# A change to a kernel

A Trainium2 kernel in raw Bass. Each change is traced through the code before it is run; then its result is given, and at the end why.

## The inputs

From the reference program:

~~~python
D_MODEL = 2048
BATCH = 1
SEQ = 256
DEPTH = 1
DEC_BATCH = 8
DEC_SEQ = 1
PAST_LEN = 1024
PAGE_SIZE = 128
M_HEADS = 4
M_DK = 256
M_DV = 256
M_CHUNK = 64
A_HEADS = 16
A_KV_HEADS = 4
A_HEAD_DIM = 64
A_GROUP = A_HEADS // A_KV_HEADS
WINDOW = 128
A_BLOCK = WINDOW
M_QK_W = M_HEADS * M_DK
M_V_W = M_HEADS * M_DV
A_Q_W = A_HEADS * A_HEAD_DIM
A_KV_W = A_KV_HEADS * A_HEAD_DIM
SPLIT_SIZES = (M_QK_W, M_QK_W, M_V_W, M_V_W, M_HEADS, M_HEADS, A_Q_W, A_KV_W, A_KV_W)
IN_COLS = 2 * M_QK_W + 2 * M_V_W + 2 * M_HEADS + A_Q_W + 2 * A_KV_W
MIX_WIDTH = M_V_W + A_Q_W
N_GROUPS = 4
EXPERTS_PER_GROUP = 8
N_EXPERTS = N_GROUPS * EXPERTS_PER_GROUP
TOP_K = 2
D_EXPERT = 512
MOE_BLOCK = 128
PLE_DIM = 256
EPS = 1e-6
kernel_name = 'hymba_mlstm_swa_hmoe_step'
_drawn_inputs = setup_inputs
def setup_inputs(seed: int = 0) -> dict:
    key = jax.random.key(seed)
    ks = jax.random.split(key, 32)
    f32 = jnp.float32
    def nrm(k, shape, scale):
        return jax.random.normal(k, shape, f32) * scale
    D = D_MODEL
    return {
        'x_prompt': nrm(ks[0], (BATCH, SEQ, D), 1.0),
        'x_sample': nrm(ks[1], (DEC_BATCH, DEC_SEQ, D), 1.0),
        'p_prompt': nrm(ks[2], (DEPTH, BATCH, SEQ, PLE_DIM), 1.0),
        'p_sample': nrm(ks[3], (DEPTH, DEC_BATCH, DEC_SEQ, PLE_DIM), 1.0),
        'state_mlstm_C': nrm(ks[4], (DEPTH, DEC_BATCH, M_HEADS, M_DV, M_DK), 0.1),
        'state_mlstm_n': nrm(ks[5], (DEPTH, DEC_BATCH, M_HEADS, M_DK), 0.5),
        'state_mlstm_m': nrm(ks[6], (DEPTH, DEC_BATCH, M_HEADS), 1.0),
        'state_swa_k': nrm(ks[7], (DEPTH, DEC_BATCH, WINDOW, A_KV_HEADS, A_HEAD_DIM), 1.0),
        'state_swa_v': nrm(ks[8], (DEPTH, DEC_BATCH, WINDOW, A_KV_HEADS, A_HEAD_DIM), 1.0),
        'g_mix': 1.0 + nrm(ks[9], (DEPTH, D), 0.05),
        'w_in': nrm(ks[10], (DEPTH, D, IN_COLS), D ** -0.5),
        'b_igate': nrm(ks[11], (DEPTH, M_HEADS), 0.1),
        'b_fgate': 3.0 + 3.0 * jax.random.uniform(ks[12], (DEPTH, M_HEADS), f32),
        'g_mh': 1.0 + nrm(ks[13], (DEPTH, M_V_W), 0.05),
        'attn_sinks': nrm(ks[14], (DEPTH, A_HEADS), 0.5),
        'w_out': nrm(ks[15], (DEPTH, MIX_WIDTH, D), MIX_WIDTH ** -0.5),
        'g_ffn': 1.0 + nrm(ks[16], (DEPTH, D), 0.05),
        'w_router_g': nrm(ks[17], (DEPTH, D, N_GROUPS), D ** -0.5),
        'b_router_g': nrm(ks[18], (DEPTH, N_GROUPS), 0.01),
        'w_router_e': nrm(ks[19], (DEPTH, D, N_EXPERTS), D ** -0.5),
        'b_router_e': nrm(ks[20], (DEPTH, N_EXPERTS), 0.01),
        'w_gate': nrm(ks[21], (DEPTH, N_EXPERTS, D, D_EXPERT), D ** -0.5),
        'w_up': nrm(ks[22], (DEPTH, N_EXPERTS, D, D_EXPERT), D ** -0.5),
        'w_down': nrm(ks[23], (DEPTH, N_EXPERTS, D_EXPERT, D), D_EXPERT ** -0.5),
        'g_ple': 1.0 + nrm(ks[24], (DEPTH, D), 0.05),
        'w_ple_gate': nrm(ks[25], (DEPTH, D, D), D ** -0.5),
        'w_ple_proj': nrm(ks[26], (DEPTH, PLE_DIM, D), PLE_DIM ** -0.5),
        'g_final': 1.0 + nrm(ks[27], (D,), 0.05),
    }
def setup_inputs(seed=0):
    import zlib
    import numpy as np
    out = dict(_drawn_inputs(seed))
    spreads = {}
    factors = {'attn_sinks': 4.213, 'b_router_g': 3.329, 'b_router_e': 3.255, 'g_ple': 6.6}
    for name, (base, spread) in spreads.items():
        noise = np.random.default_rng([zlib.crc32(name.encode()), seed]).standard_normal(out[name].shape)
        drawn = base * np.exp(spread * noise) if base else spread * noise
        out[name] = __import__('jax').numpy.asarray(drawn.astype(out[name].dtype))
    for name, factor in factors.items():
        out[name] = (out[name] * factor).astype(out[name].dtype)
    return out
~~~

## The kernel

This version passes the check below. Parts that the changes do not touch are left out, as marked.

~~~python
from collections import namedtuple
from contextlib import ExitStack
import numpy as np
import concourse.bass as bass
from concourse import mybir
F32 = mybir.dt.float32
F32R = mybir.dt.float32r
I32 = mybir.dt.int32
ALU = mybir.AluOpType
ACT = mybir.ActivationFunctionType
AX = mybir.AxisListType.X
P = 128
D = 2048
KD = D // P
SEQ, NS = 256, 8
NT = SEQ + NS
TILES = ((0, P), (P, P), (SEQ, NS))
MH, DK = 4, 256
AH, KV, HD = 16, 4, 64
WIN = 128
NG, NE, EPG = 4, 32, 8
DE = 512
PLE = 256
EPS = 1e-6
A_GROUPS = 3
X_GROUPS = 6
O_GROUPS = 4
GW = 512
CK = 4
NCH = KD // CK
SLOTS = 32
PASSES = -(-NT // SLOTS)
RAW = 6
LEAD = 6
SPL = 3
EK = 8
EI = 2
ECH = 3 * EI
C_SLOTS = 3
EXTRA = 2
PLE_FIRST = 4
FULL = 8
LATE = NE - FULL
BLOCKS = D // GW
CW = 256
CK2 = CW // P
# ... lines 47 to 53 stand in the diff
AQ0, AK0, AV0 = 0, 8, 10
MQ0, MK0, MV0, MO0 = 12, 20, 28, 36
NPT = 44
C_MQ, C_GATES, C_AQ = 0, 4096, 4104
GROUP_TILES = (AQ0, AQ0 + 4, AK0, MK0, MK0 + 4, MV0, MV0 + 4, MQ0, MQ0 + 4, MO0, MO0 + 4)
Group = namedtuple("Group", "weights col k0 k1 banks")
class Counted:
    def __init__(self, sem):
        self.sem, self.n = sem, 0
    def inc(self, ins, by=1):
        ins.then_inc(self.sem, by)
        self.n += by
        return self.n
def chain(engine, counted):
    def link(ins):
        engine.wait_ge(counted.sem, counted.inc(ins))
    return link
class Core:
    def __init__(self, nc, ctx, groups):
        self.nc, self.ctx = nc, ctx
        self.ps = ctx.enter_context(nc.psum_tensor("ps", [P, 8, 512], F32))
        self.act_chain = Counted(self.sem("act_chain"))
        self.dve_chain = Counted(self.sem("dve_chain"))
        self.pool_chain = Counted(self.sem("pool_chain"))
        self.raw_landed = [self.sem(f"raw_landed{i}") for i in range(NCH)]
        self.raw_free = self.sem("raw_free")
        self.proj_done = self.sem("proj_done")
        self.copied = {"A": self.sem("proj_copied_act"), "V": self.sem("proj_copied_dve")}
        self.groups = groups
        self.chunks = [(g, c, c == (G.k1 - G.k0) // CK - 1) for g, G in enumerate(groups)
                       for c in range((G.k1 - G.k0) // CK)]
        self.first_chunk = [self.chunks.index((g, 0, (G.k1 - G.k0) // CK == 1)) for g, G in enumerate(groups)]
    def sem(self, name, ctx=None):
        return (ctx or self.ctx).enter_context(self.nc.semaphore(name))
    def sb(self, name, shape, dt=F32, ctx=None):
# ... lines 89 to 102 left out
    nc, ps = core.nc, core.ps
# ... lines 104 to 125 left out
def act_banks(core, act, g, dst, func=ACT.Copy):
# ... lines 127 to 134 left out
            core.nc.vector.tensor_copy(dst(j), core.ps[:, j, 0:NT]).then_inc(core.copied["V"], 1)
def mix_project(core, w, hT, mixT, pT, m, ctx):
    nc, ps = core.nc, core.ps
    S = lambda name, shape, dt=F32: core.sb(name, shape, dt, ctx)
# ... lines 139 to 145 left out
    gates = S("gates", [MH, 2, NT])
# ... lines 147 to 161 left out
    core.first_spent = range(min(x.num for x in q.values()), max(x.num for x in q.values()) + 1)
    first, after = 0, core.first_chunk[A_GROUPS]
    with nc.Block() as block:
        @block.gpsimd
        def _(pool):
# ... lines 167 to 172 left out
            pool.sem_inc(q["n_consts"], 1)
            link(nc.gpsimd.memset(wg8[:], 0.0))
            link(nc.gpsimd.memset(core.ones[:], 1.0))
            pool.sem_inc(q["n_ones"], 1)
# ... lines 177 to 179 left out
            pool.sem_inc(q["n_zero"], 1)
# ... lines 181 to 185 left out
            pool.sem_inc(q["n_gate_fold"], 1)
            link(nc.gpsimd.affine_select(out=core.upper[:], in_=core.ones[:], compare_op=ALU.is_gt,
# ... lines 188 to 191 left out
            pool.sem_inc(q["m_causal"], 1)
        @block.sync
        def _(sp):
# ... lines 195 to 204 left out
            for n in range(NCH, after + NCH):
# ... lines 206 to 214 left out
                if n == NCH + 5:
                    sp.wait_ge(q["m_amax"], 16)
                    sp.dma_start(amax_wide[:].rearrange("p h t -> p (h t)"),
                                 core.amax_rows.rearrange("(o h) t -> o (h t)", o=1).to_broadcast([P, MH * SEQ])
                                 ).then_inc(q["m_amax"], 16)
        @block.tensor
        def _(pe):
# ... lines 222 to 259 left out
            nc.tensor.matmul(ps[:, 6, 0:64], core.ones[0:NS, :], diag[:].rearrange("p a b h -> p (a b h)"),
# ... lines 261 to 303 left out
        def _(dve):
# ... lines 305 to 325 left out
            for t in range(3):
                ins = V.tensor_scalar(r_rows[:, t, :], core.ones[:], r[:, t:t + 1], None, ALU.mult)
# ... lines 328 to 336 left out
                V.tensor_tensor(pT[:, GROUP_TILES[0] + j, :], ps[:, j, 0:NT], r_wide[:], ALU.mult).then_inc(core.copied["V"], 1)
            dve.wait_ge(q["gates_done"], 1)
            for b in range(2):
                own = slice(32 * b, 32 * b + MH)
                link(V.tensor_copy(gates[:, b, :], ps[own, 6, 0:NT]))
            dve.wait_ge(q["m_small"], 48)
            link(V.tensor_scalar(t1[:], gates[:, 1, :], bf[:], -1.0, ALU.add, ALU.mult))
# ... lines 344 to 347 left out
            link(V.tensor_scalar(t1[:], gates[:, 0, :], bi[:], None, ALU.add))
            link(V.tensor_tensor_scan(fsum[:], core.ones[0:MH, 0:1].to_broadcast([MH, SEQ]), lf[:, 0:SEQ], 0.0, ALU.mult, ALU.add))
# ... lines 350 to 370 left out
            eye = core.ident[0:NS, 0:NS].rearrange("p (b o) -> p b o", o=1).to_broadcast([NS, NS, MH])
            for i, row in enumerate((6, 7)):
                link(V.tensor_tensor(diag[:, i], eye, sg[:, row, :].rearrange("p (o h) -> p o h", o=1).to_broadcast([NS, NS, MH]),
                                     ALU.mult))
            dve.sem_inc(q["m_diag"], 1)
# ... lines 376 to 385 left out
def attention(core, w, out, hT, pT, mixT, ctx):
    nc, ps = core.nc, core.ps
    S = lambda name, shape, dt=F32: core.sb(name, shape, dt, ctx)
# ... lines 389 to 402 left out
    first, after = core.first_chunk[A_GROUPS], core.first_chunk[A_GROUPS + X_GROUPS]
# ... lines 404 to 409 left out
    core.spent = range(min(x.num for x in q.values()), max(x.num for x in q.values()) + 1)
    def span(b):
        return 128 * (b + 1)
    with nc.Block() as block:
        @block.gpsimd
        def _(pool):
# ... lines 416 to 420 left out
            link(nc.gpsimd.affine_select(out=mask[:], in_=mask[:], compare_op=ALU.is_gt, fill=-BIG,
# ... lines 422 to 424 left out
            pool.sem_inc(q["a_const"], 1)
        @block.sync
        def _(sp):
            sp.dma_start(sinks[:], w["attn_sinks"].to_broadcast([P, AH])).then_inc(q["a_sinks"], 16)
# ... lines 429 to 586 left out
        def _(dve):
# ... lines 588 to 603 left out
            for u in range(8):
# ... lines 605 to 609 left out
                msk = mask[:, 256 - span(b):256].rearrange("p (o c) -> p o c", o=1).to_broadcast([P, 2, span(b)])
# ... lines 611 to 615 left out
                link(nc.vector.tensor_reduce(m[:, 0, :], s, AX, ALU.max))
# ... lines 617 to 622 left out
                nc.vector.tensor_tensor(s, s, m[:, 5, :].rearrange("p (i o) -> p i o", o=1).to_broadcast([P, 4, span(b)]),
# ... lines 624 to 629 left out
            sink = sink_rows[:].to_broadcast([P, NS])
            by_row = lambda row, n: st[:, row, :].rearrange("p (b o) -> p b o", o=1).to_broadcast([P, NS, n])
            link(nc.vector.tensor_reduce(st[:, 0, :], scores, AX, ALU.max))
# ... lines 633 to 636 left out
            link(nc.vector.tensor_reduce(st[:, 3, :], sprob, AX, ALU.add))
# ... lines 638 to 640 left out
            twice = lambda x: x.rearrange("p b (o d) -> p b o d", o=1).to_broadcast([P, NS, 2, HD])
# ... lines 642 to 649 left out
def mlstm(core, w, out, hT, pT, mixT, m, ctx):
    nc, ps = core.nc, core.ps
    S = lambda name, shape, dt=F32: core.sb(name, shape, dt, ctx)
# ... lines 653 to 670 left out
    core.last_spent = range(min(x.num for x in q.values()), max(x.num for x in q.values()) + 1)
    first_group = A_GROUPS + X_GROUPS
    first, after = core.first_chunk[first_group], core.first_chunk[first_group + 2 + O_GROUPS]
# ... lines 674 to 676 left out
    with nc.Block() as block:
        @block.gpsimd
        def _(pool):
# ... lines 680 to 682 left out
            pool.sem_inc(q["m_ones"], 1)
            wide = lambda i: sg[:, i, :].rearrange("p (h o) -> p h o", o=1).to_broadcast([NS, MH, DK])
# ... lines 685 to 691 left out
            pool.sem_inc(q["m_nrec"], 1)
            nc.gpsimd.tensor_tensor(n0[:], kk, qq, ALU.mult).then_inc(q["m_nq"], 1)
        @block.sync
        def _(sp):
            def spread(b):
                src = core.kq_rows[b:b + 1, :].to_broadcast([P, 2 * MH * DK])
# ... lines 698 to 733 left out
        def _(pe):
# ... lines 735 to 794 left out
            nc.tensor.matmul(ps[:, 5, 480:512], core.ones[0:NS, :], diag[:].rearrange("p b h -> p (b h)"),
# ... lines 796 to 812 left out
            for v in range(2):
                last = nc.tensor.matmul(ps[:, 4, 480:512], core.ones[:], v4[:, v], start=(v == 0), stop=(v == 1))
# ... lines 815 to 817 left out
        def _(act):
            link = chain(act, core.act_chain)
            def copy_rows(n):
# ... lines 821 to 826 left out
                elif tile == MK0:
# ... lines 828 to 870 left out
        def _(dve):
# ... lines 872 to 931 left out
            link(V.tensor_reduce(sg[:, 9, :], n0[:], AX, ALU.add))
# ... lines 933 to 935 left out
            eye = core.ident[0:NS, 0:NS].rearrange("p (b o) -> p b o", o=1).to_broadcast([NS, NS, MH])
            V.tensor_tensor(diag[:], eye, sg[:, 9, :].rearrange("p (o h) -> p o h", o=1).to_broadcast([NS, NS, MH]),
# ... lines 938 to 955 left out
            dve.sem_inc(q["m_hh"], 1)
# ... lines 957 to 976 left out
            link(V.tensor_tensor(num[:], num[:], core.gcols[:, 16:24].rearrange("p (j o) -> p j o", o=1).to_broadcast([P, 8, NS]),
# ... lines 978 to 980 left out
def dispatch_sems(core):
    names = ("chunk_used rank_moved hot_ready pick_step picked x_gathered flag_ready "
# ... lines 983 to 985 left out
def one_hot(core, dve, rt, shared, rank):
    return core.nc.vector.tensor_tensor(rt["hot"][:], rt["slot"][:].rearrange("p (o s) -> p o s", o=1).to_broadcast([P, 6, SLOTS]),
                                 rank.rearrange("p (m o) -> p m o", o=1).to_broadcast([P, 6, SLOTS]), ALU.is_equal)
def pick_slots(core, dve, rt, shared, ix, column):
    V = core.nc.vector
    V.tensor_tensor(rt["both"][:], rt["hot"][:], rt["pick_r"][:, :, column].to_broadcast([P, 6, SLOTS]), ALU.mult
                    ).then_inc(shared["pick_step"], 1)
    dve.wait_ge(shared["pick_step"], ix + 1)
    V.tensor_tensor(rt["mine"][:], rt["both"][:, 0:3, :], rt["both"][:, 3:6, :], ALU.add).then_inc(shared["picked"], 1)
def gather_slots(core, pe, rt, shared, ix):
    nc, ps = core.nc, core.ps
    pe.wait_ge(shared["picked"], ix + 1)
    pe.sem_inc(shared["pe_tick"], 1)
    for t, (_, n) in enumerate(TILES):
        for a in range(4):
            last = nc.tensor.matmul(ps[a * SLOTS:(a + 1) * SLOTS, 2, :], rt["mine"][0:n, t, :],
                                    core.x_res[0:n, t, a * GW:(a + 1) * GW], start=(t == 0), stop=(t == 2))
    last.then_inc(shared["x_gathered"], 1)
# ... lines 1004 to 1006 left out
def x_copy(core, dve, rt, shared, ix):
    dve.wait_ge(shared["x_turned"], ix + 2)
    gain = rt["gain"][:].rearrange("p i (k o) -> p k i o", o=1).to_broadcast([P, EK, EI, SLOTS])
# ... lines 1010 to 1012 left out
def choose_rows(core, dve, rt, shared, j, first):
    V, acc = core.nc.vector, core.acc
    V.tensor_tensor(acc["both"].rearrange("p m (q s) -> p m q s", q=4),
                    rt["hot"][:].rearrange("p m (o s) -> p m o s", o=1).to_broadcast([P, 6, 4, SLOTS]),
                    rt["pick_w"][:, :, first].rearrange("p m (q o) -> p m q o", o=1).to_broadcast([P, 6, 4, SLOTS]), ALU.mult
                    ).then_inc(shared["sel_step"], 1)
    dve.wait_ge(shared["sel_step"], j + 1)
    V.tensor_tensor(acc["mine"], acc["both"][:, 0:3, :], acc["both"][:, 3:6, :], ALU.add).then_inc(shared["sel_ready"], 1)
def rows_turn(core, pe, shared, j):
    nc, ps, mine = core.nc, core.ps, core.acc["mine"]
# ... lines 1023 to 1032 left out
    nc, ps, acc = core.nc, core.ps, core.acc
# ... lines 1034 to 1040 left out
    V, ps, acc = core.nc.vector, core.ps, core.acc
# ... lines 1042 to 1047 left out
    nc, ps = core.nc, core.ps
# ... lines 1049 to 1059 left out
    nc, ps, mine = core.nc, core.ps, core.acc["mine"]
# ... lines 1061 to 1082 left out
    nc, ps = core.nc, core.ps
# ... lines 1084 to 1094 left out
def route(core, w, out, part, mixT, space, rt, shared, ctx):
    nc, ps = core.nc, core.ps
    S = lambda name, shape, dt=F32: core.sb(name, shape, dt, ctx)
# ... lines 1098 to 1107 left out
    both, before = S("both", [P, 4, NE]), S("before", [P, 3, NE])
# ... lines 1109 to 1111 left out
    valid = S("valid", [P, 1])
# ... lines 1113 to 1115 left out
    names = ("r_xT r_added r_ss r_wr_landed r_wr r_br r_pin r_wp r_const r_squared r_turned r_taken r_taken1 r_logits "
             "r_l_copied r_folded r_mean r_root r_in1 r_in2 r_exp1 r_exp2 "
             "r_rank r_before r_counted r_ranked r_state r_c r_nT r_n r_cstored").split()
# ... lines 1119 to 1126 left out
    def pool(pool):
        link = chain(pool, core.pool_chain)
# ... lines 1129 to 1134 left out
        link(G.tensor_tensor(wr, wr, core.gcols[:, 24:40].rearrange("p (k o) -> p k o", o=1).to_broadcast([P, KD, WIDE]),
                             ALU.mult))
        pool.sem_inc(q["r_wr"], 1)
        for k in range(8, KD):
            G.tensor_tensor(part[:, k, :], part[:, k, :], oT[:, k, :], ALU.add).then_inc(q["r_added"], 1)
        link(G.memset(both[:, 3, :], 0.0))
        link(G.iota(down4[:], pattern=[[-1, NG]], base=NG, channel_multiplier=0, allow_small_or_imprecise_dtypes=True))
        link(G.iota(down32[:], pattern=[[-1, NE]], base=NE, channel_multiplier=0, allow_small_or_imprecise_dtypes=True))
        link(G.memset(valid[:], 1.0))
        link(G.affine_select(out=valid[:], in_=valid[:], compare_op=ALU.is_gt, fill=0.0, base=NS, pattern=[[0, 1]],
# ... lines 1145 to 1147 left out
        link(G.iota(rt["level"][:], pattern=[[SLOTS, PASSES]], base=0, channel_multiplier=0, allow_small_or_imprecise_dtypes=True))
# ... lines 1149 to 1158 left out
        pool.sem_inc(q["r_const"], 1)
    def sync(sp):
# ... lines 1161 to 1172 left out
        sp.dma_start(br[:, 0:NG], w["b_router_g"].to_broadcast([P, NG])).then_inc(q["r_br"], 16)
        sp.dma_start(br[:, NG:NL], w["b_router_e"].to_broadcast([P, NE])).then_inc(q["r_br"], 16)
# ... lines 1175 to 1195 left out
    def tensor(pe):
# ... lines 1197 to 1223 left out
                for h in range(MH):
                    last = nc.tensor.matmul(ps[32 * h:32 * h + 1, 3, 0:DK], core.end_cols[:, b, h:h + 1],
                                            ktok[:, b, h * DK:(h + 1) * DK], start=(b == 0), stop=(b == 1))
            last.then_inc(q["r_nT"], 1)
        pe.sem_inc(shared["chunk_used"], ECH)
        pe.sem_inc(shared["x_turned"], 1)
        for g in range(4):
            project_chunk(core, pe, mixT, first + 2 * g)
            if g:
                turn(g - 1)
                logits(g - 1)
            project_chunk(core, pe, mixT, first + 2 * g + 1)
        for tiles in (range(3), range(3, 4)):
            turn(3, tiles)
            logits(3, tiles)
        state(0, 0)
        pe.wait_ge(q["r_const"], 1)
        pe.wait_ge(q["r_l_copied"], 1)
        for t, (t0, n) in enumerate(TILES):
            last = nc.tensor.matmul(ps[0:n, 0, t * NL:(t + 1) * NL], lT[:, t0:t0 + n], both_halves[:], start=True, stop=True)
        last.then_inc(q["r_folded"], 1)
        state(0, 1)
        state(1, 0)
        state(1, 1)
        state(2, 0)
        state(2, 1)
        pe.wait_ge(q["r_c"], 1)
        normaliser()
        pe.wait_ge(q["r_rank"], 1)
        rows = both[:, 0:3, :].rearrange("p t e -> p (t e)")
        nc.tensor.matmul(ps[:, 0, P:P + 3 * NE], core.upper[:], rows, start=True, stop=False)
        for t in range(2):
            for u in range(t + 1, 3):
                last = nc.tensor.matmul(ps[:, 0, P + u * NE:P + (u + 1) * NE], core.ones[:], both[:, t, :], start=False, stop=(t == 1))
# ... lines 1258 to 1268 stand in the diff
        for g in range(4):
            own = slice(g * GW, (g + 1) * GW)
            for t in (0, 2):
                n = TILES[t][1]
                act.wait_ge(q["r_turned"], 3 * g + t + 1)
                link(nc.scalar.activation(junk[0:n, :], ps[0:n, 4 + t, :], ACT.Square, accum_out=ss[0:n, t, g:g + 1]))
            if g == 3:
                act.sem_inc(q["r_squared"], 1)
                act.wait_ge(q["r_mean"], 1)
                nc.scalar.activation(r[:], r[:], ACT.Sqrt).then_inc(q["r_root"], 1)
            for t in (0, 2):
                n = TILES[t][1]
                nc.scalar.activation(core.x_res[0:n, t, own], ps[0:n, 4 + t, :], ACT.Copy).then_inc(q["r_taken"], 1)
        def state_out(h):
            act.wait_ge(q["r_state"], h + 1)
            nc.scalar.activation(cout[h], ps[:, state_bank[h], :], ACT.Copy).then_inc(q["r_c"], 1)
            act.wait_ge(q["r_c"], h + 1)
            act.dma_start(out["prompt_C"][0, 0, h].rearrange("(v p) k -> p v k", p=P),
                          cout[h].rearrange("p (v k) -> p v k", v=2)).then_inc(q["r_cstored"], 16)
        for h in range(MH - 1):
            state_out(h)
        act.wait_ge(q["r_nT"], 1)
        for h in range(MH):
            nc.scalar.activation(junk[32 * h:32 * h + 1, 0:DK], ps[32 * h:32 * h + 1, 3, 0:DK], ACT.Copy).then_inc(q["r_n"], 1)
        slots_copy(core, act, rt, shared, 0)
        state_out(MH - 1)
        act.wait_ge(q["r_in1"], 1)
        nc.scalar.activation(a[:], a[:], ACT.Exp).then_inc(q["r_exp1"], 1)
        act.wait_ge(q["r_in2"], 1)
        nc.scalar.activation(c[:, 5, :], c[:, 5, :], ACT.Exp).then_inc(q["r_exp2"], 1)
        act.wait_ge(q["r_n"], MH)
        for h in range(MH):
            act.dma_start(out["prompt_n"][0, :, h, :], junk[32 * h:32 * h + 1, 0:DK]).then_inc(q["r_cstored"], 16)
    def vector(dve):
        link = chain(dve, core.dve_chain)
        V = nc.vector
        wide = lambda row, n: row.rearrange("p (t o) -> p t o", o=1).to_broadcast([P, 3, n])
        over = lambda row, n: row.rearrange("p (o e) -> p o e", o=1).to_broadcast([P, 3, n])
# ... lines 1307 to 1314 left out
            if g:
                square(g - 1)
            for j in range(4):
                dve.wait_ge(q["r_added"], 4 * g + j + 1)
                bank_done(core, dve, first_group + g, j)
                V.tensor_tensor(oT[:, 4 * g + j, :], ps[:, j, 0:NT], part[:, 4 * g + j, :], ALU.add).then_inc(core.copied["V"], 1)
        square(3)
        dve.wait_ge(q["r_logits"], 1)
        V.tensor_copy(lT, ps[:, 7, 0:NT]).then_inc(q["r_l_copied"], 1)
        dve.wait_ge(q["r_squared"], 1)
        link(V.tensor_reduce(r[:], ss[:], AX, ALU.add))
        V.tensor_scalar(r[:], r[:], 1.0 / D, EPS, ALU.mult, ALU.add).then_inc(q["r_mean"], 1)
        dve.wait_ge(q["r_root"], 1)
        link(V.reciprocal(r[:], r[:]))
        dve.wait_ge(q["r_folded"], 1)
        dve.wait_ge(q["r_br"], 32)
        dve.wait_ge(q["r_const"], 1)
        for t, (_, n) in enumerate(TILES):
            link(V.scalar_tensor_tensor(lg[0:n, t, :], ps[0:n, 0, t * NL:(t + 1) * NL], r[0:n, t:t + 1], br[0:n, :], ALU.mult, ALU.add))
        gl, le = lg[:, :, 0:NG], lg[:, :, NG:NL]
        def first_max(src, n, top, onehot, tmp, down):
            link(V.tensor_reduce(top, src, AX, ALU.max))
            link(V.tensor_tensor(tmp, src, wide(top, n), ALU.is_equal))
            link(V.tensor_tensor(tmp, tmp, over(down[:], n), ALU.mult))
            link(V.tensor_reduce(c[:, 9, :], tmp, AX, ALU.max))
            link(V.tensor_tensor(onehot, tmp, wide(c[:, 9, :], n), ALU.is_equal))
        first_max(gl, NG, c[:, 0, :], b4[:], a[:], down4)
        link(V.tensor_scalar(b4[:], b4[:], 1.0, BIG, ALU.subtract, ALU.mult))
        link(V.tensor_tensor(el[:].rearrange("p t (g e) -> p t g e", g=NG), le.rearrange("p t (g e) -> p t g e", g=NG),
                             b4[:].rearrange("p t (g o) -> p t g o", o=1).to_broadcast([P, 3, NG, EPG]), ALU.add))
        first_max(el[:], NE, c[:, 3, :], pick[:, 0], both[:, 0:3, :], down32)
        link(V.scalar_tensor_tensor(el[:], pick[:, 0], -2.0 * BIG, el[:], ALU.mult, ALU.add))
        first_max(el[:], NE, c[:, 4, :], pick[:, 1], both[:, 0:3, :], down32)
        link(V.tensor_tensor(both[:, 0:3, :], pick[:, 0], pick[:, 1], ALU.add))
        dve.sem_inc(q["r_rank"], 1)
# ... lines 1350 to 1374 stand in the diff
        link(V.tensor_reduce(c[:, 1, :], a[:], AX, ALU.add))
        link(V.reciprocal(c[:, 2, :], c[:, 1, :]))
        dve.wait_ge(q["r_exp2"], 1)
        link(V.tensor_scalar(c[:, 6, :], c[:, 5, :], 1.0, None, ALU.add))
        link(V.reciprocal(c[:, 7, :], c[:, 6, :]))
        link(V.tensor_tensor(rt["wt"][:, 0, :], c[:, 7, :], c[:, 2, :], ALU.mult))
        link(V.tensor_tensor(rt["wt"][:, 1, :], rt["wt"][:, 0, :], c[:, 5, :], ALU.mult))
        link(V.tensor_tensor(rt["pick_w"][:].rearrange("p (i t) e -> p i t e", i=2), pick[:],
                             rt["wt"][:].rearrange("p i (t o) -> p i t o", o=1).to_broadcast([P, 2, 3, NE]), ALU.mult))
    return {"pool": pool, "sync": sync, "tensor": tensor, "scalar": scalar, "vector": vector, "extra": extra, "wp_landed": q["r_wp"], "state_stored": (q["r_cstored"], 32 * MH),
            "pin_landed": (q["r_pin"], 16), "free": oT}
def expert_chunk(core, w, m, i, e, at):
    rows = w[("w_gate", "w_up", "w_down")[m]][0]
    rows = rows.rearrange("e (i p k) c -> e i p (k c)", i=EI, p=P)
    return rows[bass.ds(e, 1), i, :, :].rearrange("o p c -> (o p) c"), ring_slot(core, at)
def ring_slot(core, at):
    half = ECH // 2
    part = core.raw[:, 2 * at:2 * at + 2, :] if at < half else core.more[:, 2 * (at - half):2 * (at - half) + 2, :]
    return part.rearrange("p a c -> p (a c)")
def experts(core, w, rt, routing, finish, q, ctx):
    nc, ps = core.nc, core.ps
    S = lambda name, shape, dt=F32: core.sb(name, shape, dt, ctx)
    xe, xT, gu, fold = rt["xe"], rt["xT"], rt["gu"], rt["fold"]
    sig, hid = S("sig", [P, 4, SLOTS]), S("hid", [P, 4, SLOTS])
    moved = S("rank_moved", [P, 6])
    tail = core.tail
    flag, acc, groups = rt["flag"], core.acc, NE // 4
    landed = core.expert_landed
    GATE, UP, XB, GB, YB = 0, 1, 2, 3, 4
    def chunk(at):
        return ring_slot(core, at)
    def passes(engine, first, body, between, after=None):
        engine.wait_ge(q["flag_ready"], 1)
        more = engine.value_load(flag[0:1, 1:2], min_val=0, max_val=1)
        first()
        with engine.If(more > 0):
            between()
            with engine.Fori(1, PASSES) as p:
                need = engine.value_load(flag[0:1, bass.ds(p, 1)], min_val=0, max_val=1)
# ... lines 1414 to 1417 left out
    with nc.Block() as block:
        @block.sync
        def _(sp):
# ... lines 1421 to 1451 left out
            def all_landed():
                sp.wait_ge(q["first_steps"], 32)
                for i in range(EI):
                    sp.wait_ge(landed[2 * EI + i], 16 * FULL)
                    sp.sem_inc(landed[2 * EI + i], 16 * LATE)
# ... lines 1457 to 1463 left out
        def _(act):
# ... lines 1465 to 1498 left out
            def first():
                act.sem_inc(q["y_copied_act"], 2)
# ... lines 1501 to 1509 left out
            def as_if_down():
                act.sem_inc(q["y_copied_act"], 2 * LATE)
# ... lines 1512 to 1517 left out
        def _(dve):
# ... lines 1519 to 1554 left out
            def first():
                dve.sem_inc(q["sum_taken"], SUMS)
                dve.sem_inc(q["late_ready"], 1)
                dve.sem_inc(q["late_rows"], 1)
# ... lines 1559 to 1562 left out
            def body(p):
                V.tensor_scalar(moved[:], rt["rank"][:], rt["level"][:, bass.ds(p, 1)], None, ALU.subtract
# ... lines 1565 to 1573 left out
                dve.sem_inc(q["dve_tick"], 1)
            def as_if_down():
                dve.sem_inc(q["h_ready"], LATE)
                dve.sem_inc(q["y_copied_dve"], 2 * LATE)
                dve.sem_inc(q["sum_taken"], LATE // 4 * SUMS)
            def all_added():
                dve.sem_inc(q["slow_added"], 1)
# ... lines 1581 to 1584 left out
        def _(pe):
            def x_turn(ix):
                pe.wait_ge(q["gathered"], ix + 1)
                pe.sem_inc(q["pe_tick"], 1)
# ... lines 1589 to 1595 left out
            def project(m, i, n):
# ... lines 1597 to 1601 left out
                elif early:
# ... lines 1603 to 1605 left out
                for k in range(EK):
# ... lines 1607 to 1611 left out
                    elif early:
# ... lines 1613 to 1628 left out
            def down(n):
                pe.wait_ge(q["h_ready"], n + 1)
                pe.wait_ge(q["y_copied_act"], n * 2 + 2)
                for i in range(EI):
                    pe.wait_ge(landed[2 * EI + i], n * 16 + 16)
                    for k in range(2):
                        for a in range(4):
                            last = nc.tensor.matmul(ps[a * SLOTS:(a + 1) * SLOTS, YB, :], hid[:, 2 * i + k, :],
                                                    chunk(2 * EI + i)[:, k * D + a * GW:k * D + (a + 1) * GW],
                                                    start=(i + k == 0), stop=(i + k == EI))
                    last.then_inc(q["chunk_used"], 1)
            def four(p, i, ple=False, back=False):
                j = p * groups + i
                for q4 in range(4):
# ... lines 1643 to 1651 left out
                    gather_slots(core, pe, rt, q, p * (NE + 1) + e + 1)
# ... lines 1653 to 1656 left out
                    down(n)
# ... lines 1658 to 1666 left out
            def late(i):
                for q4 in range(4):
# ... lines 1669 to 1675 left out
                    gather_slots(core, pe, rt, q, e + 1)
# ... lines 1677 to 1690 left out
            def body(p):
                pe.wait_ge(q["x_copied"], p * (NE + 1))
                gather_slots(core, pe, rt, q, p * (NE + 1))
# ... lines 1694 to 1700 left out
            def as_if_down():
                late_done()
                pe.sem_inc(q["chunk_used"], 2 * LATE)
                pe.sem_inc(q["sum_made"], LATE // 4 * SUMS)
            def passes_done():
                pe.wait_ge(q["slow_added"], 1)
                pe.sem_inc(q["passes_done"], 1)
# ... lines 1708 to 1722 left out
def finish_stage(core, w, shared, out_y):
    nc, ps, acc = core.nc, core.ps, core.acc
# ... lines 1725 to 1734 left out
    NC = D // CW
    GROUPS, PAIRS, LAST = LATE // 4, KD // 2, NC - 1
# ... lines 1737 to 1744 left out
    TAKEN = KD * LAST - DEFER
    def tiles(c):
        return KD - DEFER if c == LAST - 1 else KD
    def units(c, j):
        each = [tiles(c) // GROUPS + (i < tiles(c) % GROUPS) for i in range(GROUPS)]
# ... lines 1750 to 1759 left out
    def wide(row):
        return row.rearrange("p (o t) -> p o t", o=1).to_broadcast([P, 2, NT])
    def sync(sp):
        def down(c, j):
            n = c * GROUPS + j
            if n < EI:
                return
            place = (n - EI) % PLACES
            if n < EI + PLACES:
                sp.wait_ge(shared["chunk_used"], (FULL + 1) * ECH + (LATE - 1) * 2 * EI + place + 1)
            else:
                sp.wait_ge(q["down_done"], n - PLACES + 1)
            load_step(core, w, sp, c, j, place, step_landed[place])
# ... lines 1773 to 1778 left out
        for c in range(NC):
            for j in range(GROUPS):
                down(c, j)
                if (c, j) in ((0, GROUPS - 1), (1, 2)):
                    piece(c)
                if 1 < c < LAST and j == GROUPS - 2:
                    piece(c)
        piece(LAST)
        for first, end in STORES:
            sp.wait_ge(q["t_done"], end)
            sp.dma_start(out_y[:, 2 * first:2 * end, :], x[:, 2 * first:2 * end, :]).then_inc(q["t_stored"], 16)
        sp.wait_ge(q["t_stored"], 16 * len(STORES))
    def tensor(pe):
        def down(c, j):
            n = c * GROUPS + j
            if n < EI:
                pe.wait_ge(shared["first_steps"], 16 * EI)
            else:
                pe.wait_ge(step_landed[(n - EI) % PLACES], 16 * ((n - EI) // PLACES + 1))
            if n >= 2:
                pe.wait_ge(q["y_taken"], n - 1)
            for k in range(4):
                for i in range(4):
                    l = 4 * j + i
                    last = nc.tensor.matmul(ps[i * SLOTS:(i + 1) * SLOTS, Y_BANKS[n % 2], 0:CW], late_h[:, 4 * l + k, :],
                                            weights(n, i, k), start=(k == 0), stop=(k == 3))
            last.then_inc(q["down_done"], 1)
        def sums(c, j):
            n = c * GROUPS + j
            pe.wait_ge(q["y_taken"], n + 1)
            if j == 0 and c:
                pe.wait_ge(q["x_added"], 2 * c)
            for f in range(CK2):
                last = nc.tensor.matmul(ps[:, SUM_BANKS[f], 0:NT], bounce[n % 2][:, f * P:(f + 1) * P], late_rowsT[:, j, :],
                                        start=(j == 0), stop=(j == GROUPS - 1))
                if j == GROUPS - 1:
                    last.then_inc(q["block_ready"], 1)
            if j < GROUPS - 1:
                last.then_inc(q["sums_done"], 1)
        def piece_ready(c):
            pe.wait_ge(gate_landed[c % 2], 16 * (c // 2 + 1))
        def gate_tile(c, n, bank):
            if n == 0:
                piece_ready(c)
                pe.wait_ge(q["x_scaled"], CK2 * (c + 1))
            both = [(b, k) for b in ((c - 1, c) if c == LAST and n >= KD - DEFER else (c,)) for k in range(CK2)]
            for b, k in both:
                last = nc.tensor.matmul(ps[:, bank, 0:NT], gate_weights(b, n, k), scaled[:, b % 2, k, :],
                                        start=((b, k) == both[0]), stop=((b, k) == both[-1]))
            last.then_inc(q["gate_done"], 1)
        def gates(c, j):
            for n in units(c, j):
                u = c * KD + n
                if u >= 4:
                    pe.wait_ge(q["gate_taken"], u - 3)
                gate_tile(c, n, GATE_BANKS[u % 4])
        def most_total():
            pe.wait_ge(q["totalled"], LAST)
            for f in range(CK2):
                nc.tensor.matmul(ps[:, FIRST_TOTAL, 0:NT], core.ones[:], total[:, f, :], start=(f == 0), stop=False)
        def first_total():
            pe.wait_ge(q["squared"], NC)
            for f in range(CK2):
                last = nc.tensor.matmul(ps[:, FIRST_TOTAL, 0:NT], core.ones[:], squares[LAST % 2][:, f, :], start=False, stop=(f == CK2 - 1))
            last.then_inc(q["t_total"], 1)
        def last_total(i):
            pe.wait_ge(q["y_squared"], i + 1)
            for f in range(2):
                last = nc.tensor.matmul(ps[:, LAST_TOTAL, 0:NT], core.ones[:], squares[i % 2][:, f, :],
                                        start=(i + f == 0), stop=(i + f == PAIRS))
            last.then_inc(q["t_total"], 1)
        for c in range(NC):
            for j in range(GROUPS):
                if c == 0:
                    down(c, j)
                    if j:
# ... lines 1855 to 1870 stand in the diff
            elif i == 2:
                pe.wait_ge(q["x_added"], CK2 * NC)
            else:
                pe.wait_ge(q["logit_ready"], i - 2)
            for n in (2 * i, 2 * i + 1):
                gate_tile(LAST, n, PAIR_BANKS[i % 3] + n % 2)
            if i == 0:
                first_total()
            if i >= 4:
                last_total(i - 4)
        for i in range(PAIRS - 4, PAIRS):
            last_total(i)
    def scalar(act):
        def bounced(c, j):
            n = c * GROUPS + j
            act.wait_ge(q["down_done"], n + 1)
            if n >= 2:
                before = n - 2
                if before % GROUPS == GROUPS - 1:
                    act.wait_ge(q["block_ready"], CK2 * (before // GROUPS + 1))
                else:
                    act.wait_ge(q["sums_done"], before // GROUPS * (GROUPS - 1) + before % GROUPS + 1)
            nc.scalar.activation(bounce[n % 2], ps[:, Y_BANKS[n % 2], 0:CW], ACT.Copy).then_inc(q["y_taken"], 1)
        def scale(c):
            if c >= 2:
                act.wait_ge(q["gate_done"], KD * (c - 1))
            for f in range(CK2):
                kk = CK2 * c + f
                act.wait_ge(q["x_added"], kk + 1)
                nc.scalar.activation(scaled[:, c % 2, f, :], x[:, kk, :], ACT.Copy, scale=core.gcols[:, 40 + kk:41 + kk]
                                     ).then_inc(q["x_scaled"], 1)
        def square(c):
            if c >= 2:
                act.wait_ge(q["totalled"], c - 1)
            nc.scalar.activation(squares[c % 2], x[:, CK2 * c:CK2 * (c + 1), :], ACT.Square).then_inc(q["squared"], 1)
# ... lines 1906 to 1918 left out
        for c in range(NC):
            for j in range(GROUPS):
# ... lines 1921 to 1925 left out
                if c == LAST and j == 0:
                    nc.scalar.activation(junk, core.eps[:], ACT.Sqrt)
        scale(LAST)
        square(LAST)
# ... lines 1930 to 1944 left out
    def vector(dve):
        link = chain(dve, core.dve_chain)
        V = nc.vector
        def added(c):
            for f in range(CK2):
                kk = CK2 * c + f
                dve.wait_ge(q["block_ready"], kk + 1)
                V.tensor_tensor(x[:, kk, :], ps[:, SUM_BANKS[f], 0:NT], x[:, kk, :], ALU.add).then_inc(q["x_added"], 1)
        def add_squares(c):
            dve.wait_ge(q["squared"], c + 1)
            if c:
                dve.wait_ge(q["totalled"], c)
                V.tensor_tensor(total, squares[c % 2], total, ALU.add).then_inc(q["totalled"], 1)
            else:
                V.tensor_copy(total, squares[0]).then_inc(q["totalled"], 1)
        def taken(c, n):
            u = c * KD + n
            dve.wait_ge(q["gate_done"], u + 1)
            src = ps[:, GATE_BANKS[u % 4], 0:NT]
            if c:
                V.tensor_tensor(pre[:, n, :], src, pre[:, n, :], ALU.add).then_inc(q["gate_taken"], 1)
            else:
                V.tensor_copy(pre[:, n, :], src).then_inc(q["gate_taken"], 1)
        def inverse(n):
            dve.wait_ge(q["t_root"], n)
            V.reciprocal(root, root).then_inc(q["t_ready"], 1)
        def logits(i):
            own = pre[:, 2 * i:2 * i + 2, :]
            bank = PAIR_BANKS[i % 3]
            dve.wait_ge(q["gate_done"], TAKEN + 2 * i + 2)
            V.tensor_tensor(own, ps[:, bank:bank + 2, 0:NT], own, ALU.add).then_inc(q["logit_ready"], 1)
        def rooted_logits(i):
            own = pre[:, 2 * i:2 * i + 2, :]
            dve.wait_ge(q["logit_ready"], i + 1)
            V.tensor_tensor(own, own, wide(root), ALU.mult).then_inc(q["t_scaled"], 1)
        def update(i):
            dve.wait_ge(q["gate_ready"], i + 1)
            link(V.tensor_tensor(gate[i % 3], gate[i % 3], ple_pair(core, i), ALU.mult))
            own = x[:, 2 * i:2 * i + 2, :]
            V.tensor_tensor(own, own, gate[i % 3], ALU.add).then_inc(q["x_updated"], 1)
        for c in range(NC):
            if c:
                for n in range(tiles(c - 1)):
                    taken(c - 1, n)
                    if n == 2:
                        add_squares(c - 1)
            added(c)
        logits(0)
        inverse(1)
        dve.wait_ge(q["t_ready"], 1)
        rooted_logits(0)
        for i in range(PAIRS):
            if i + 1 < PAIRS:
                logits(i + 1)
                rooted_logits(i + 1)
            update(i)
        inverse(2)
        dve.wait_ge(q["t_ready"], 2)
        for i in range(PAIRS):
            own = slice(2 * i, 2 * i + 2)
            dve.wait_ge(q["y_weighted"], 2 * i + 2)
            V.tensor_tensor(x[:, own, :], pre[:, own, :], wide(root), ALU.mult).then_inc(q["t_done"], 1)
    return {"sync": sync, "tensor": tensor, "scalar": scalar, "vector": vector}
def projection_groups():
    def groups(weights, cols, k0, k1, banks):
        return [Group(weights, c, k0, k1, banks) for c in cols]
    four = [g * GW for g in range(O_GROUPS)]
    tiles = [(t - MQ0) * P + C_MQ for t in GROUP_TILES[A_GROUPS:]]
    return (groups("w_in", [C_AQ], 0, KD, "VVVV") + groups("w_in", [C_AQ + g * GW for g in range(1, A_GROUPS)], 0, KD, "AAVV")
            + groups("w_in", tiles[:X_GROUPS], 0, KD, "AAVV") + groups("w_in", tiles[X_GROUPS:], 0, KD, "AAAA")
            + groups("w_out", four, KD // 2, KD, "AAAA") + groups("w_out", four, 0, KD // 2, "VVVV"))
def build(nc, w, out):
    with ExitStack() as ctx:
        core = Core(nc, ctx, projection_groups())
        core.laid_chunks = w["mix_chunks"]
        core.raw = core.sb("raw", [P, RAW, 2048])
        core.x_res = core.sb("x_res", [P, 3, D])
        core.gain_row = core.sb("gain_row", [P, D])
        core.state_landed = [core.sem(f"state_landed{i}") for i in range(C_SLOTS)]
        core.amax_rows = nc.dram_tensor("amax_rows", (MH, SEQ), F32, kind="Internal").ap()
        core.kq_rows = nc.dram_tensor("kq_rows", (NS, 2 * MH * DK), F32, kind="Internal").ap()
        core.ident, core.ones = core.sb("ident", [P, P]), core.sb("ones", [P, P])
        core.upper, core.gcols = core.sb("upper", [P, P]), core.sb("gcols", [P, 72])
        core.eps, core.early = core.sb("eps", [P, 1]), core.sb("early", [P, EK * GW])
        core.end_cols = core.sb("end_cols", [P, 2, MH])
        core.more = core.sb("more", [P, RAW, 2048])
# ... lines 2031 to 2033 left out
        with ExitStack() as mix:
            S = lambda name, shape: core.sb(name, shape, F32, mix)
# ... lines 2036 to 2045 left out
        core.gate_landed = 16 * (len(core.chunks) // NCH) + 16
        core.expert_landed = [core.sem(f"expert_landed{i}") for i in range(ECH)]
        rt = {"slot": core.sb("slot", [P, SLOTS]), "level": core.sb("level", [P, PASSES]), "wt": core.sb("wt_tok", [P, 2, 3]),
              "rank": core.sb("rank", [P, 6]), "pick_w": core.sb("pick_w", [P, 6, NE]), "hot": core.sb("hot", [P, 6, SLOTS]),
              "both": core.sb("both_slots", [P, 6, SLOTS]), "mine": core.sb("mine", [P, 3, SLOTS]),
              "pick_r": core.sb("pick_r", [P, 6, NE + 1]), "flag": core.sb("flag", [1, PASSES], I32),
              "fold": core.sb("fold", [P, SLOTS]), "gain": core.sb("ffn_gain", [P, EI, EK]), "xe": core.sb("xe", [P, GW])}
        space = core.sb("space", [P, 2080])
        core.wp = [pair[:, 0:D], space[:, 0:D]]
# ... lines 2055 to 2059 left out
        core.pinT = core.sb("pinT", [P, 2, NT])
        core.tail = {"pps": core.sb("pps", [P, GW])}
        with ExitStack() as s:
            shared = dispatch_sems(core)
            routing = route(core, w, out, hT, mixT, space, rt, shared, s)
            core.acc = {"x": routing["free"], "y": core.early[:, 0:D],
                        "both": core.gain_row[:, 0:768].rearrange("p (m c) -> p m c", m=6),
# ... lines 2067 to 2080 left out
def kernel(**inputs):
# ... lines 2082 to 2091 left out
    gates = np.asarray(inputs["w_in"])[0, :, C_GATES:C_GATES + 2 * MH].reshape(KD, P, 2 * MH)
    turned = {"x_turned": x.T.reshape(KD, P, NT).transpose(1, 0, 2), "g_cols": np.concatenate(columns, axis=1),
              "gate_cols": gates.transpose(1, 0, 2)}
# ... lines 2095 to 2119 left out
~~~

## The check

Each version is built for the chip and then run in the instruction-level simulator with its race detector on. The run must end, and the outputs must be finite and agree with the reference within bounds. A version can fail by a data race, a semaphore race, a deadlock, NaN or inf, wrong values, a read of memory that it has not written, or a refusal by the build. The simulator fills memory that was never written with NaN and refuses most reads of bytes that still belong to an earlier tile.

## Change 1, to the kernel above

~~~diff
--- before.py
+++ after.py
@@ -47,7 +47,7 @@
 CUTS = tuple((c * CK2 // CK, c * CK2 % CK, c * CK2 % CK + CK2) for c in range(D // CW))
 PLACES = 4
 WARM = 9
-DEFER = 6
+DEFER = 16
 SUMS = 1 + KD
 BIG = 1.0e30
 WIDE = 64
@@ -1258,11 +1258,11 @@
         last.then_inc(q["r_ranked"], 1)
         pe.wait_ge(q["r_taken"], 8)
         pe.wait_ge(q["r_taken1"], 4)
+        pe.wait_ge(q["r_before"], 1)
+        nc.tensor.matmul(ps[:, 6, 0:NE], core.ones[:], before[:, 2, :], start=True, stop=True).then_inc(q["r_counted"], 1)
+        gather_slots(core, pe, rt, shared, 0)
         state(3, 0)
-        gather_slots(core, pe, rt, shared, 0)
         state(3, 1)
-        pe.wait_ge(q["r_before"], 1)
-        nc.tensor.matmul(ps[:, 0, 2 * P:2 * P + NE], core.ones[:], before[:, 2, :], start=True, stop=True).then_inc(q["r_counted"], 1)
     def scalar(act):
         link = chain(act, core.act_chain)
         act.wait_ge(q["r_ss"], 1)
@@ -1350,25 +1350,25 @@
         link(V.tensor_tensor(rt["pick_r"][:, :, 0:NE].rearrange("p (i t) e -> p i t e", i=2), pick[:],
                              r[:].rearrange("p (o t u) -> p o t u", o=1, u=1).to_broadcast([P, 2, 3, NE]), ALU.mult))
         link(V.tensor_tensor(c[:, 9, :], rt["pick_r"][:, 0:3, 0], rt["pick_r"][:, 3:6, 0], ALU.add))
+        link(V.tensor_tensor(before[:, 1, :], both[:, 0, :], both[:, 1, :], ALU.add))
+        link(V.scalar_tensor_tensor(before[:, 2, :], both[:, 2, :], valid[:], before[:, 1, :], ALU.mult, ALU.add))
+        dve.sem_inc(q["r_before"], 1)
         dve.wait_ge(q["r_ranked"], 1)
         ranks = ps[:, 0, P:P + 3 * NE].rearrange("p (t e) -> p t e", t=3)
         link(V.tensor_tensor(rt["mine"][:], rt["slot"][:].rearrange("p (o s) -> p o s", o=1).to_broadcast([P, 3, SLOTS]),
                              ranks[:, :, 0:1].to_broadcast([P, 3, SLOTS]), ALU.is_equal))
         V.tensor_tensor(rt["mine"][:], rt["mine"][:], wide(c[:, 9, :], SLOTS), ALU.mult).then_inc(shared["picked"], 1)
         dve.sem_inc(shared["pick_step"], 1)
+        dve.wait_ge(q["r_counted"], 1)
+        link(V.tensor_reduce(c[:, 8, 0:1], ps[:, 6, 0:NE], AX, ALU.max))
+        V.tensor_tensor(rt["flag"][:], c[0:1, 8, 0:1].to_broadcast([1, PASSES]), rt["level"][0:1, :], ALU.is_gt
+                        ).then_inc(shared["flag_ready"], 1)
         ranks = ps[:, 0, P:P + 3 * NE].rearrange("p (o e) -> p o e", o=1).to_broadcast([P, 2, 3 * NE])
         link(V.tensor_tensor(taken.rearrange("p (i t) e -> p i (t e)", i=2), ranks, pick[:].rearrange("p i t e -> p i (t e)"), ALU.mult))
-        link(V.tensor_tensor(before[:, 1, :], both[:, 0, :], both[:, 1, :], ALU.add))
-        link(V.scalar_tensor_tensor(before[:, 2, :], both[:, 2, :], valid[:], before[:, 1, :], ALU.mult, ALU.add))
-        dve.sem_inc(q["r_before"], 1)
         link(V.tensor_reduce(rt["rank"][:], taken, AX, ALU.add))
         link(one_hot(core, dve, rt, shared, rt["rank"][:]))
         V.tensor_tensor(a[:], gl, wide(c[:, 0, :], NG), ALU.subtract).then_inc(q["r_in1"], 1)
         V.tensor_tensor(c[:, 5, :], c[:, 4, :], c[:, 3, :], ALU.subtract).then_inc(q["r_in2"], 1)
-        dve.wait_ge(q["r_counted"], 1)
-        link(V.tensor_reduce(c[:, 8, 0:1], ps[:, 0, 2 * P:2 * P + NE], AX, ALU.max))
-        V.tensor_tensor(rt["flag"][:], c[0:1, 8, 0:1].to_broadcast([1, PASSES]), rt["level"][0:1, :], ALU.is_gt
-                        ).then_inc(shared["flag_ready"], 1)
         dve.wait_ge(shared["gain_landed"], 16)
         x_copy(core, dve, rt, shared, 0)
         dve.wait_ge(q["r_exp1"], 1)
@@ -1855,16 +1855,11 @@
                         sums(c, j - 1)
                     if j == GROUPS - 1:
                         sums(c, j)
-                elif j == GROUPS - 1:
-                    gates(c - 1, j)
-                    if c == LAST:
-                        most_total()
-                    down(c, j)
-                    sums(c, j)
                 else:
                     down(c, j)
                     gates(c - 1, j)
                     sums(c, j)
+        most_total()
         for i in range(PAIRS):
             if i in (0, 1):
                 pe.wait_ge(q["gate_taken"], TAKEN)
~~~

### Trace

1. Hunks in order.
 - Hunk 1: `DEFER` goes from 6 to 16. It feeds `TAKEN`, `tiles`, `units` and the split `n >= KD - DEFER` in `gate_tile`.
 - Hunk 2 (PE in `route`): the `r_counted` matmul moves ahead of `gather_slots` and `state(3, *)`. Its output moves from bank 0 columns 256..287 to bank 6 columns 0..31. The gather now precedes `state(3, 0)`.
 - Hunk 3 (DVE in `route`): the `before` ops and `r_before` move ahead of the `r_ranked` wait. The `r_counted` wait, max and `flag` move up, before `taken`, and read bank 6.
 - Hunk 4 (PE in `finish_stage`): the special branch for `j == GROUPS - 1` goes. `most_total()` now runs once, after the c loop.

2. Constants for the finish stage. NC = 2048 // 256 = 8, LAST = 7, GROUPS = 24 // 4 = 6, PAIRS = 8, CK2 = 2 and KD = 16. TAKEN = 16 * 7 - 16 = 96, where it was 106. `tiles(c)` gives 16 for c = 0..5 and `16 - 16 = 0` for c = 6. In `units(6, j)` every entry of `each` is 0 // 6 + (i < 0) = 0, so no tile of piece 6 is issued in the loop. The rest of `units` is left out.

3. Hunk 2: is bank 6 free when the count is written? The printed users of bank 6 in `route` are the turned tiles `ps[0:n, 4 + t, :]` with t = 2, read by ScalarE. The last such read is the copy that increments `r_taken`, four groups of two, making 8. The PE has `pe.wait_ge(q["r_taken"], 8)` just above the new matmul, so those reads are complete. The bank may also be a state bank for some head, but `state_bank` is left out. The operands are `core.ones` [128,128] and `before[:, 2, :]` [128,32], both in SBUF, and the 32 fp32 columns fit one bank; `start=True` alone in bank 6 accumulates nothing. The access is legal.

4. Hunk 3: are the inputs of `before` ready at the new place? `both[:, 0:3, :]` was written by the linked sum that precedes `r_rank`. `valid` comes from Pool, and DVE waited `r_const` earlier. Both ops are linked, so `r_before` rises after the second has completed. The concurrent PE access to `both` in the ranking matmuls only reads. `c[:, 8, 0:1]` is linked before `flag` reads it, and `rt["level"]` is built before `r_const`. That closes.

5. Can hunks 2 and 3 wait on each other? DVE: `r_before` rises, `r_ranked` is awaited, `picked` is incremented, `r_counted` is awaited. PE: `r_ranked` increments, then come the waits on `r_taken` 8, `r_taken1` 4 and `r_before`, then the count, then `gather_slots` with `picked >= 1`. The count needs only `r_before`, and the gather needs only `picked`, both earlier on DVE than the wait on `r_counted`. ScalarE reaches `r_taken` 8 after `r_mean`, which DVE produced earlier. ScalarE then runs `state_out(0..2)`, `slots_copy`, `state_out(3)`, so having the gather ahead of `state(3, 0)` agrees with that order. No cycle shows here. Bodies of `state` and `slots_copy` are left out.

6. Hunk 4, first trips. At c = 1, j = 0 the PE does `down(1,0)`, `gates(0,0)`, `sums(1,0)`. At j = 5 it now takes the same order, where gates came first before. The wait in `down` is on `y_taken >= n - 1`, which ScalarE's `bounced` provides from earlier `down_done` values. `sums(c, 0)` needs `x_added >= 2c`, which DVE gives in `added(c-1)`. DVE's `taken` follows `gate_done`, and the PE's gates wait on `gate_taken >= u - 3`. Before `added(c)` DVE needs all 16 tiles of c - 1, and the PE issues the last of them at j = 5, ahead of `sums(c,5)`. No cycle for c up to 6.

7. Which increments feed the moved `most_total`? It opens with `pe.wait_ge(q["totalled"], LAST)`, so it needs 7. `totalled` is raised once by each `add_squares`. The printed caller is in DVE's main loop: `for n in range(tiles(c - 1)): taken(c - 1, n)` and, inside it, `if n == 2: add_squares(c - 1)`.
 - c = 1: range(16), n = 2 is met, `add_squares(0)`, totalled = 1.
 - c = 4: `add_squares(3)`, totalled = 4.
 - c = 6: `add_squares(5)`, totalled = 6.
 - c = 7: `tiles(6)` = 0, so the loop body never runs and `add_squares(6)` is never called.
 With DEFER = 6 the range was 10, so n = 2 was met and totalled reached 7. Now it stops at 6.

8. Could another place supply the seventh? DVE's `vector` is printed in full; after the loop it goes to `logits(0)`, which waits `gate_done >= 96 + 2`. Those two gate tiles are issued by the PE only in the PAIRS loop, which follows `most_total()`. The PE therefore waits at `totalled >= 7`, and DVE waits at `gate_done >= 98` with 96 present. The names used by ScalarE's printed code do not raise `totalled`: `square(c)` only waits on `c - 1`, and `square(7)` needs 6, which is met. Even an addition elsewhere after `logits(0)` could not come in time. The PE never gets past this wait.

9. Remaining place: landing of gate piece 6. `piece_ready(c)` is called only for `n == 0` of a piece. With no tile of piece 6 in the loop, `gate_tile(LAST, 0)` waits only on `gate_landed[1] >= 64` for piece 7, while `both` reads `gate_weights(6, n, k)` for every n. The wait on `gate_landed[0] >= 64` is gone. That read stands after `most_total()` on the PE queue, so it is not reached. `scaled` is covered: `x_scaled >= 16` includes piece 6.

10. Weighing. The route reordering holds on the printed lines. One fault comes from `DEFER = 16`: the missing `add_squares(6)`, which stops the PE on every schedule; the landing wait for piece 6, also missing, lies beyond that stop. The forecast is a hang at `totalled >= 7`, with `totalled` standing at 6.

Verdict before the run: it deadlocks (chance of passing: 3 in 100).

### Result

The version deadlocked.

~~~text
DeadlockException: Deadlock detected!
simulate(): machine quiescent with 19 timeline(s) still parked — deadlock:
  The program has branches, so an instruction said to be still to come may never run.
  Core 0: PE is stuck at I-8798 (Matmult, kernel.py:1838): totalled (Sem118) is 6 and must be >= 7. Everything found on this core that adds to it has run; DVE I-5024 (TensorTensor, kernel.py:1952) is the last in program order.
  Core 0: PL is stuck at I-8977 (EventSemaphore): barrier_Pool_Activation_PE_DVE_SP_gather (Sem96) is 0 a
~~~

## Trying a fix

Step 7 of the trace found the stop. In the message, PE's `Sem118`, `totalled`, is 6 and must be 7, because `tiles(6)` is 0 and `add_squares(6)` is skipped. Step 9 found the lost landing wait for piece 6. The message is cut at PL's line.

~~~diff
--- before.py
+++ after.py
@@ -1820,4 +1820,6 @@
         def gate_tile(c, n, bank):
             if n == 0:
+                if c == LAST:
+                    piece_ready(c - 1)
                 piece_ready(c)
                 pe.wait_ge(q["x_scaled"], CK2 * (c + 1))
@@ -1984,4 +1986,6 @@
                     if n == 2:
                         add_squares(c - 1)
+                if tiles(c - 1) < 3:
+                    add_squares(c - 1)
             added(c)
         logits(0)
~~~

`add_squares(6)` now runs once, before `added(7)`, so `totalled` reaches 7. It waits for `squared` 7, which the passing version also awaited before `added(7)`. The first deferred tile now awaits `gate_landed[0]` at 64 as well as `gate_landed[1]`. The remaining risk is in left-out lines: the waits of `piece`, and buffers that may be reused while piece 6 is still read by all 16 deferred tiles. A pass is likely. Chance of passing: 82 in 100.

The patched version passed the check.

The pass confirms that the seventh `add_squares` lifts the stop. The piece 6 landing wait was never tested alone, so its need is not shown; the patched version was not run on a chip. The patch cures the fault and keeps `DEFER = 16`, the route reordering and the moved `most_total()`. A call to `add_squares(6)` between `added(LAST)` and `logits(0)` would also precede DVE's wait for `gate_done`.

## Why change 1 failed

The rule comes from the code: a wait needs increments that add up to the value it waits for. In the passing kernel `DEFER = 6` gave `tiles(6)` = 10, so n = 2 was met and the seventh increment came. Those ten tiles also made the PE wait for the landing of piece 6 at its tile 0.

A chip would hang too (not run): the increment is absent from the program, so the PE would wait for ever.

The trace in hindsight. The deciding steps were 7 and 8, and both hold, as does the arithmetic of step 2.

The first result settles the doubt in step 8 about other increments of `totalled`: the message says all have run. It does not settle step 9, since the PE stopped earlier. The patched version restores the landing wait for piece 6 with `piece_ready(c - 1)`. Its pass also covers the route reordering of steps 3 to 5, which had touched the left-out `state_bank`, `state` and `slots_copy`.

To carry over. When a constant that sets a loop's trip count changes, recount the increments and landing waits that are issued only at a particular trip, such as `n == 2` or `n == 0`, especially where the count can reach zero.
